# A change to a kernel

A Trainium2 kernel in Tile. Each change is traced through the code before it is run; then its result is given, and at the end why.

## The inputs

From the reference program:

~~~python
D_MODEL = 1024
BATCH = 1
SEQ = 512
DEPTH = 1
CHUNK = 64
Q_BLOCK = 128
N_HEADS_A = 4
HEAD_DIM_A = 128
D_QK_A = 2 * N_HEADS_A * HEAD_DIM_A
D_V_A = 2 * N_HEADS_A * HEAD_DIM_A
D_CONV = D_MODEL
CONV_WIDTH = 3
N_BUCKETS = 32
MAX_DISTANCE = 128
N_GROUPS = 4
EXPERTS_PER_GROUP = 8
N_EXPERTS = N_GROUPS * EXPERTS_PER_GROUP
TOP_K = 2
D_EXPERT = 512
MOE_BLOCK = 512
LN_EPS = 1e-5
RMS_EPS = 1e-6
DEEPNORM_ALPHA = (2.0 * DEPTH) ** 0.25
DEEPNORM_BETA = (8.0 * DEPTH) ** -0.25
N_IN = 2 * D_QK_A + D_V_A + 3 * D_CONV + 2 * D_MODEL
SPLITS = (D_QK_A, 2 * D_QK_A, 2 * D_QK_A + D_V_A,
          2 * D_QK_A + D_V_A + D_CONV, 2 * D_QK_A + D_V_A + 2 * D_CONV,
          2 * D_QK_A + D_V_A + 3 * D_CONV, 2 * D_QK_A + D_V_A + 3 * D_CONV + D_MODEL)
kernel_name = 'hybrid_diffattn_shortconv_hiermoe_deepnorm'
~~~

The reference program's inputs, by name, type and shape:

~~~text
x: float32 [1, 512, 1024]
ln_in_g: float32 [1024]
ln_in_b: float32 [1024]
w_in: float32 [1, 1024, 8192]
b_gate: float32 [1, 2, 1024]
lambda_q: float32 [1, 2, 128]
lambda_k: float32 [1, 2, 128]
subln_g: float32 [1, 256]
rel_bias: float32 [32, 4]
conv_w: float32 [1, 3, 1, 1024]
w_a_proj: float32 [1, 1024, 1024]
w_b_proj: float32 [1, 1024, 1024]
w_o: float32 [1, 1024, 1024]
ln1_g: float32 [1, 1024]
ln1_b: float32 [1, 1024]
w_group: float32 [1, 1024, 4]
b_group: float32 [1, 4]
w_sub: float32 [1, 4, 1024, 8]
b_sub: float32 [1, 4, 8]
w_gate_e: float32 [1, 32, 1024, 512]
w_up_e: float32 [1, 32, 1024, 512]
w_down_e: float32 [1, 32, 512, 1024]
ln2_g: float32 [1, 1024]
ln2_b: float32 [1, 1024]
~~~

## The kernel

This version passes the check below. Parts that the changes do not touch are left out, as marked.

~~~python
from contextlib import ExitStack
import numpy as np
import concourse.bass as bass
import concourse.tile as tile
from concourse import mybir
from concourse._compat import with_exitstack
from concourse.masks import make_identity
F32 = mybir.dt.float32
F32R = mybir.dt.float32r
BF = mybir.dt.bfloat16
I32 = mybir.dt.int32
AF = mybir.ActivationFunctionType
OP = mybir.AluOpType
AX = mybir.AxisListType
PE, ACT, DVE = mybir.EngineType.PE, mybir.EngineType.Activation, mybir.EngineType.DVE
PSUM = bass.MemoryType.PSUM
DRAM = bass.MemoryType.DRAM
S, D = 512, 1024
NT = S // 128
KC = D // 128
H = 4
NE, DE = 32, 512
ALPHA = 2.0 ** 0.25
# ... lines 24 to 26 left out
NPAGE = 22
NDIFF = 640
@with_exitstack
def block(ctx: ExitStack, tc, a, out, dump=None, stop=None):
    nc = tc.nc
    ctx.enter_context(tc.manual_schedule())
    pages = ctx.enter_context(tc.tile_pool(name="pages", bufs=NPAGE))
    small = ctx.enter_context(tc.tile_pool(name="small", bufs=1))
    work = ctx.enter_context(tc.tile_pool(name="work", bufs=2))
# ... lines 36 to 68 stand in the diff
    w_in = rows_of(a["w_in"][0])
    relb = small.tile([32, H], F32, name="relb")
    setup = page("setup")
# ... lines 72 to 77 left out
    def gb_load(name, g, b):
        t = page(name, (1, 2, D))
        nc.scalar.dma_start(t[:, 0], g)
        nc.scalar.dma_start(t[:, 1], b)
        return t
    gb_in = gb_load("gbr_in", *(a[n].rearrange("(o d) -> o d", o=1) for n in ("ln_in_g", "ln_in_b")))
    nc.scalar.dma_start(prm[0:16], a["b_gate"][0].rearrange("g (k p) -> (g k) p", p=128))
    nc.scalar.dma_start(prm[16:40], a["conv_w"][0].rearrange("w o (k p) -> (w o k) p", p=128))
# ... lines 86 to 97 stand in the diff
    class Unit:
        def __init__(self, src, name):
            self.src, self.name = src, name
        def load(self):
            self.raw = page("raw_" + self.name, (128, KC, 256))
            nc.sync.dma_start(self.raw, self.src)
# ... lines 104 to 116 left out
    wa, wb, wo = rows_of(a["w_a_proj"][0]), rows_of(a["w_b_proj"][0]), rows_of(a["w_o"][0])
# ... lines 118 to 134 left out
    class Experts:
        def __init__(self):
            self.free, self.next, self.tiles = 0, 0, {e: [] for e in range(NE)}
            up = lambda n: a[n][0].rearrange("e (k p) f -> e p k f", p=128)
            self.g, self.u, self.d = up("w_gate_e"), up("w_up_e"), up("w_down_e")
# ... lines 140 to 155 left out
    experts = Experts()
    ident = small.tile([128, 128], F32, name="ident")
    make_identity(nc, ident)
# ... lines 159 to 164 stand in the diff
    ps_pv = mix.enter_context(tc.tile_pool(name="ps_pv", bufs=1, space=PSUM))
    def load_gb(rows, name, pool, tag):
        pg = page(name, (128, 2, D))
        for j in range(2):
            for c in range(2):
                ps = pool.tile([128, 512], F32, name=tag)
                nc.tensor.matmul(ps, ones[0:1, :], rows[:, j, c * 512:(c + 1) * 512])
                nc.scalar.copy(pg[:, j, c * 512:(c + 1) * 512], ps)
        return pg[:, 0], pg[:, 1]
    g_in, b_in = load_gb(gb_in, "gb_in", ps_tp, "tp")
# ... lines 175 to 180 left out
    ps = ps_tp.tile([128, 512], F32, name="tp")
# ... lines 182 to 188 left out
    nc.vector.tensor_sub(lam2[:, 2:3], lam2[:, 1:2], lam2[:, 0:1])
    nc.vector.tensor_scalar(lam2[:, 3:4], lam2[:, 2:3], -LAM_INIT, None, op0=OP.add)
    nlam = small.tile([128, 1], F32, name="nlam")
# ... lines 192 to 197 stand in the diff
    utl = lambda k: UTL[k // 4][:, k % 4, :]
    def transpose_split(src, dst_h, dst_l, tt):
        for i in range(2):
            ps = ps_tp.tile([128, 512], F32, name="tp")
# ... lines 202 to 209 left out
    def tok_group(unit, lh, ll, tt, dst):
        ps = ps_mm.tile([128, 512], F32, name="mm")
        o = ps[:, 0:256]
        sl = slice(tt * 128, (tt + 1) * 128)
        for k in range(KC):
            nc.tensor.matmul(o, lh(k)[:, sl], unit.hi[:, k], start=(k == 0), stop=False)
            nc.tensor.matmul(o, ll(k)[:, sl], unit.hi[:, k], start=False, stop=False)
            nc.tensor.matmul(o, lh(k)[:, sl], unit.lo[:, k], start=False, stop=(k == KC - 1))
        dst(o)
# ... lines 219 to 237 stand in the diff
    prep(3, 3)
    v_group(0, 3)
    v_group(1, 2)
    v_group(1, 3)
    BT = page("bias_t", (128, H, 512))
    nc.vector.tensor_copy(relb_b, relb.unsqueeze(2).to_broadcast([32, H, 128]))
    def bias_tile(h):
        ps = ps_lg.tile([128, 2, 512], F32, name="lg")
        nc.tensor.matmul(ps[:, 0], relb_b[:, h], onehot[:, 0:512])
        nc.tensor.matmul(ps[:, 1, 0:128], relb_b[:, h], onehot[:, 512:640])
        bv = page(f"bv{h}", (128, 1024))
        nc.scalar.copy(bv[:, 0:640], ps.rearrange("p a b -> p (a b)")[:, 0:640])
        scr = dram.tile([128, NDIFF + 1], F32, name=f"scr{h}")
        nc.scalar.dma_start(scr[:, 0:NDIFF], bv[:, 0:NDIFF])
        skew = scr.rearrange("p c -> (p c)")[127:127 + 128 * NDIFF].rearrange("(p c) -> p c", c=NDIFF)
# ... lines 253 to 268 stand in the diff
            p = P[:, m, 0:W]
            nc.vector.scalar_tensor_tensor(p, lg[:, m, 0:W], SCALE, BT[:, h, 512 - W:512],
                                           op0=OP.mult, op1=OP.add)
# ... lines 272 to 277 stand in the diff
        nc.vector.scalar_tensor_tensor(P[:, 0, 0:W], P[:, 1, 0:W], sm[:, 5:6], P[:, 0, 0:W],
                                       op0=OP.mult, op1=OP.add)
        yield
# ... lines 281 to 306 stand in the diff
        def __init__(self):
            self.todo, self.run = [], []
        def step(self):
# ... lines 310 to 317 left out
    def col_group(unit, c, xh, xl, dst):
        ps = ps_mm.tile([128, 512], F32, name="mm")
        sl = slice(c * 128, (c + 1) * 128)
# ... lines 321 to 326 left out
    for tt in range(NT):
# ... lines 328 to 332 left out
    ui = 3
    for tt in range(NT):
# ... lines 335 to 337 left out
    ui = 4
    for h in range(H):
        qk[h] = page(f"qk{h}", (128, 4, 512))
        for kind in range(2):
# ... lines 342 to 348 left out
            ui += 1
        behind.todo += [(h, qb) for qb in range(NT)]
    if dump:
# ... lines 352 to 359 stand in the diff
            col_group(units[ui], c, uth, utl,
                      lambda o: nc.scalar.activation(m(k), o, AF.Sigmoid, bias=pcol[:, k:k + 1]))
            if c == 0:
                prep(ui + 3, ui + 2)
            behind.step()
        ui += 1
    while behind.run or behind.todo:
# ... lines 367 to 373 stand in the diff
            col_group(units[ui], c, oth, otl, lambda o: nc.vector.tensor_mul(m(k), o, m(k)))
# ... lines 375 to 384 stand in the diff
            nc.scalar.copy(T[:, c], o)
        def after_ch(c, o):
            k = 2 * j + c
# ... lines 388 to 395 left out
        def after_cb(c, o):
# ... lines 397 to 399 left out
            nc.scalar.copy(czh(k), y)
            nc.vector.tensor_sub(czl(k), y, czh(k).bitcast(F32))
        for fn in (after_cc, after_ch, after_cb):
            for c in range(2):
                col_group(units[ui], c, uth, utl, lambda o: fn(c, o))
# ... lines 405 to 414 stand in the diff
        for c in range(2):
            k = 2 * j + c
            col_group(units[ui], c, uth, utl,
# ... lines 418 to 421 left out
        for c in range(2):
            k = 2 * j + c
            def after_yb(o):
                nc.vector.tensor_mul(sb[c], o, sb[c])
                nc.vector.tensor_add(m(k), m(k), sb[c])
                nc.scalar.copy(mth(k), m(k))
                nc.vector.tensor_sub(mtl(k), m(k), mth(k).bitcast(F32))
            col_group(units[ui], c, czh, czl, after_yb)
            if c == 0:
                prep(ui + 3, ui + 2)
# ... lines 432 to 443 stand in the diff
                prep(ui + 4, ui + 3 if j else ui + 2)
            o_group(ui, j, tt)
        ui += 1
    prep(NU, NU)
    experts.load(5)
    iota1 = small.tile([128, 64], F32, name="iota1")
    nc.gpsimd.iota(iota1, pattern=[[1, 64]], base=1, channel_multiplier=0,
                   allow_small_or_imprecise_dtypes=True)
    desc = small.tile([128, NE], F32, name="desc")
    nc.gpsimd.iota(desc, pattern=[[-1, NE]], base=NE, channel_multiplier=0,
                   allow_small_or_imprecise_dtypes=True)
    tri = small.tile([128, 128], BF, name="tri")
    onesb = small.tile([128, 128], BF, name="onesb")
    nc.gpsimd.memset(onesb, 1.0)
    nc.gpsimd.affine_select(out=tri, in_=onesb, pattern=[[1, 128]], compare_op=OP.is_gt, fill=0.0,
                            base=0, channel_multiplier=-1)
# ... lines 460 to 485 stand in the diff
    RK = small.tile([128, NT, NE], F32, name="rk")
    G = small.tile([128, NT, NE], F32, name="g")
# ... lines 488 to 497 stand in the diff
            for k in range(4):
# ... lines 499 to 514 stand in the diff
        nc.vector.reduce_max(col(0), L[:, 0:4], axis=AX.X)
        nc.vector.tensor_scalar(col(1), col(0), -1.0, None, op0=OP.mult)
        nc.scalar.activation(t4, L[:, 0:4], AF.Exp, bias=col(1), accum_out=col(2))
        nc.vector.scalar_tensor_tensor(no, L[:, 0:4], col(0), desc[:, 0:4], op0=OP.is_equal, op1=OP.mult)
        nc.vector.reduce_max(col(3), no, axis=AX.X)
# ... lines 520 to 526 stand in the diff
        for i in range(2):
            nc.vector.reduce_max(col(4 + i), ms, axis=AX.X)
            nc.vector.scalar_tensor_tensor(ky, ms, col(4 + i), desc, op0=OP.is_equal, op1=OP.mult)
            nc.vector.reduce_max(col(6 + i), ky, axis=AX.X)
# ... lines 531 to 538 stand in the diff
        nc.tensor.matmul(rk[:, 0:NE], tri, mem, start=(tt == 0), stop=True)
        if tt == NT - 1:
# ... lines 541 to 549 stand in the diff
        nc.vector.reciprocal(col(11), col(10))
# ... lines 551 to 573 stand in the diff
    ps_cb = ctx.enter_context(tc.tile_pool(name="ps_cb", bufs=2, space=PSUM))
    ps_mi = ctx.enter_context(tc.tile_pool(name="ps_mi", bufs=1, space=PSUM))
    GU = [ps_gu.tile([128, 2, 2, 128], F32, name=f"gu{i}") for i in range(2)]
    Y = ps_y.tile([128, 4, 256], F32, name="y")
    for t in (*GU, Y):
# ... lines 579 to 586 stand in the diff
                                    op=OP.is_equal)
        for tt in range(NT):
            nc.vector.tensor_tensor(SG[:, tt], S_[:, tt].bitcast(F32),
                                    G[:, tt, 4 * g:4 * g + 4].unsqueeze(2).to_broadcast([128, 4, 64]),
                                    op=OP.mult)
        XG = page(f"xg{g}", (128, KC, 256))
        for k in range(KC):
            if k % 2 == 0:
                ps = ps_cb.tile([128, 512], F32, name="cb")
            o = ps[:, (k % 2) * 256:(k % 2) * 256 + 256]
            sl = slice(k * 128, (k + 1) * 128)
            for tt in range(NT):
                nc.tensor.matmul(o, part(XH, tt)[:, sl], S_[:, tt], start=(tt == 0), stop=False)
                nc.tensor.matmul(o, part(XL, tt)[:, sl], S_[:, tt], start=False, stop=(tt == NT - 1))
            if k % 2:
                (nc.scalar.copy if k % 4 == 1 else nc.vector.tensor_copy)(
                    XG[:, k - 1:k + 1], ps.rearrange("p (k s) -> p k s", k=2))
# ... lines 604 to 669 stand in the diff
                ps = ps_cb.tile([128, 512], F32, name="cb")
# ... lines 671 to 677 stand in the diff
                yield
    def advance(gen, n):
# ... lines 680 to 782 stand in the diff
            for i in range(4):
                t = page(f"lw{i}", (128, 2, 2, DE))
                nc.sync.dma_start(t[:, :, 0], experts.g[bass.ds(ev, 1), :, 2 * i:2 * i + 2])
                nc.sync.dma_start(t[:, :, 1], experts.u[bass.ds(ev, 1), :, 2 * i:2 * i + 2])
                pg.append(t)
            for i in range(2):
# ... lines 789 to 795 stand in the diff
            nc.vector.reduce_sum(gs, le, axis=AX.X)
            for tt in range(NT):
                F = page(f"lx{tt}")
                xt = F[:, 0:1024].rearrange("p (k s) -> p k s", k=KC)
                h = F[:, 1024:1536]
                ht = F[:, 1536:2048].rearrange("p (f s) -> p f s", f=4)
                for i in range(2):
                    ps = ps_cb.tile([128, 512], F32, name="cb")
                    for k in range(4):
                        sl = slice((4 * i + k) * 128, (4 * i + k + 1) * 128)
# ... lines 806 to 810 left out
                    ps = ps_cb.tile([128, 512], F32, name="cb")
# ... lines 812 to 818 left out
                ps = ps_mi.tile([128, 512], F32, name="mi")
# ... lines 820 to 822 left out
                for hf in range(2):
                    ps = ps_cb.tile([128, 512], F32, name="cb")
                    for f in range(4):
                        nc.tensor.matmul(ps, ht[:, f], pg[4 + f // 2][:, f % 2, hf * 512:(hf + 1) * 512],
                                         start=(f == 0), stop=(f == 3))
                    o = u(tt)[:, hf * 512:(hf + 1) * 512]
# ... lines 829 to 835 stand in the diff
    n = np.abs(rel)
    nf = np.maximum(n, 1).astype(np.float32)
# ... lines 838 to 854 left out
~~~

## The check

Each version is built for the chip and then run in the instruction-level simulator with its race detector on. The run must end, and the outputs must be finite and agree with the reference within bounds. A version can fail by a data race, a semaphore race, a deadlock, NaN or inf, wrong values, a read of memory that it has not written, or a refusal by the build. The simulator fills memory that was never written with NaN and refuses most reads of bytes that still belong to an earlier tile. Tile gives a tile its slot at its first write; tiles of one tag take their slots in the order in which the code first writes them, while other ready work may be reordered; a deadlock over slots is found when the kernel is built.

## Change 1, to the kernel above

~~~diff
--- before.py
+++ after.py
@@ -36,33 +36,44 @@
     dram = ctx.enter_context(tc.tile_pool(name="dram", bufs=1, space=DRAM))
     def page(name, shape=(128, 2048), dt=F32):
         return pages.tile(list(shape), dt, name=name, tag="pg")
+    class Late:
+        def __init__(self, name, dt):
+            self.name, self.dt, self.pages = name, dt, {}
+        def at(self, k):
+            i = k // 4
+            if i not in self.pages:
+                self.pages[i] = page(f"{self.name}{i}", (128, 4, S), self.dt)
+            return self.pages[i][:, k % 4, :]
     def rows_of(w):
         return w.rearrange("(k p) c -> p k c", p=128)
     def rsqrt(dst, src, eps, scale, name):
-        n = src.shape[1]
-        v = work.tile([128, n], F32, name=name + "_v")
-        i = work.tile([128, n], I32, name=name + "_i")
-        t = work.tile([128, n], F32, name=name + "_t")
+        v = work.tile([128, 1], F32, name=name + "_v")
+        i = work.tile([128, 1], I32, name=name + "_i")
+        t = work.tile([128, 1], F32, name=name + "_t")
         y = i.bitcast(F32)
         nc.vector.tensor_scalar(v, src, scale, eps, op0=OP.mult, op1=OP.add)
-        nc.vector.tensor_scalar(i, v.bitcast(I32), 1, None, op0=OP.logical_shift_right)
-        nc.vector.tensor_scalar(i, i, -1, 0x5F3759DF, op0=OP.mult, op1=OP.add)
-        for last in (False, False, True):
-            nc.vector.tensor_mul(t, y, y)
-            nc.vector.tensor_mul(t, t, v)
-            nc.vector.tensor_scalar(t, t, -0.5, 1.5, op0=OP.mult, op1=OP.add)
-            nc.vector.tensor_mul(dst if last else y, y, t)
-    def layer_norm(t, g, b, dst):
+        nc.vector.tensor_scalar(i, v.bitcast(I32), -0.5, float(0x5F3759DF), op0=OP.mult, op1=OP.add)
+        for three in (3.0, 12.0):
+            nc.vector.scalar_tensor_tensor(t, y, v, y, op0=OP.mult, op1=OP.mult)
+            nc.vector.scalar_tensor_tensor(y, t, -three, y, op0=OP.add, op1=OP.mult)
+        nc.vector.scalar_tensor_tensor(t, y, v, y, op0=OP.mult, op1=OP.mult)
+        nc.vector.tensor_scalar(t, t, -1.0 / 8192, 768.0 / 8192, op0=OP.mult, op1=OP.add)
+        nc.vector.tensor_mul(dst, y, t)
+    HALF = (slice(0, 512), slice(512, 1024))
+    def norm_stats(t):
         st = work.tile([128, 2, 6], F32, name="ln_st")
         mv = work.tile([128, 2], F32, name="ln_mv")
         rs = work.tile([128, 1], F32, name="ln_rs")
         for i in range(2):
-            nc.vector.bn_stats(st[:, i], t[:, i * 512:(i + 1) * 512])
+            nc.vector.bn_stats(st[:, i], t[:, HALF[i]])
         nc.vector.bn_aggr(mv, st)
         rsqrt(rs, mv[:, 1:2], 1e-5, 1.0, "ln")
-        nc.vector.tensor_scalar(dst, t, mv[:, 0:1], rs, op0=OP.subtract, op1=OP.mult)
-        nc.vector.tensor_mul(dst, dst, g)
-        nc.vector.tensor_add(dst, dst, b)
+        return mv[:, 0:1], rs
+    def layer_norm(t, g, b):
+        mu, rs = norm_stats(t)
+        for h in HALF:
+            nc.vector.scalar_tensor_tensor(t[:, h], t[:, h], mu, g[:, h], op0=OP.subtract, op1=OP.mult)
+            nc.vector.scalar_tensor_tensor(t[:, h], t[:, h], rs, b[:, h], op0=OP.mult, op1=OP.add)
     U = [page(f"u{i}", (128, 2, D)) for i in range(2)]
     u = lambda tt: U[tt // 2][:, tt % 2, :]
     x_rows = a["x"][0].rearrange("(t p) d -> t p d", p=128)
@@ -86,12 +97,13 @@
     nc.scalar.dma_start(prm[40:42], a["subln_g"].rearrange("o (k p) -> (o k) p", p=128))
     nc.scalar.dma_start(relb, a["rel_bias"])
     wr = small.tile([128, KC, 36], F32, name="wr")
-    rbias = small.tile([36, 1], F32, name="rbias")
+    rbias = small.tile([128, 36], F32, name="rbias")
+    rrow = small.tile([1, 36], F32, name="rrow")
     nc.gpsimd.dma_start(wr[:, :, 0:4], rows_of(a["w_group"][0]))
     for g in range(4):
         nc.gpsimd.dma_start(wr[:, :, 4 + 8 * g:12 + 8 * g], rows_of(a["w_sub"][0, g]))
-    nc.gpsimd.dma_start(rbias[0:4], a["b_group"].rearrange("o g -> g o"))
-    nc.gpsimd.dma_start(rbias[4:36], a["b_sub"][0].rearrange("g (s o) -> (g s) o", o=1))
+    nc.gpsimd.dma_start(rrow[:, 0:4], a["b_group"])
+    nc.gpsimd.dma_start(rrow[:, 4:36], a["b_sub"].rearrange("o g s -> o (g s)"))
     nc.scalar.dma_start(onehot, a["bucket_onehot"])
     nc.scalar.dma_start(lqk[:, 0], a["lambda_q"])
     nc.scalar.dma_start(lqk[:, 1], a["lambda_k"])
@@ -159,6 +171,7 @@
     ones = small.tile([128, 128], F32, name="ones")
     nc.gpsimd.memset(ones, 1.0)
     mix = ExitStack()
+    att = mix.enter_context(tc.tile_pool(name="att", bufs=2))
     ps_mm = mix.enter_context(tc.tile_pool(name="ps_mm", bufs=3, space=PSUM))
     ps_lg = mix.enter_context(tc.tile_pool(name="ps_lg", bufs=1, space=PSUM))
     ps_tp = mix.enter_context(tc.tile_pool(name="ps_tp", bufs=2, space=PSUM))
@@ -192,6 +205,9 @@
     ps = ps_tp.tile([128, 512], F32, name="tp")
     nc.tensor.matmul(ps[:, 0:1], ones[0:1, :], lam2[:, 3:4])
     nc.vector.tensor_copy(nlam, ps[:, 0:1])
+    ps = ps_tp.tile([128, 512], F32, name="tp")
+    nc.tensor.matmul(ps[:, 0:36], ones[0:1, :], rrow)
+    nc.vector.tensor_copy(rbias, ps[:, 0:36])
     UTH = [page(f"uth{i}", (128, 4, S), F32R) for i in range(2)]
     UTL = [page(f"utl{i}", (128, 4, S), F32R) for i in range(2)]
     uth = lambda k: UTH[k // 4][:, k % 4, :]
@@ -219,19 +235,19 @@
     def v_group(j, tt):
         tok_group(units[j], uth, utl, tt,
                   lambda o: nc.vector.tensor_copy(V[tt // 2][:, tt % 2, j * 256:(j + 1) * 256], o))
-    layer_norm(u(0), g_in, b_in, u(0))
+    layer_norm(u(0), g_in, b_in)
     prep(2, 1)
     transpose_split(u(0), UTH, UTL, 0)
-    layer_norm(u(1), g_in, b_in, u(1))
+    layer_norm(u(1), g_in, b_in)
     v_group(0, 0)
     transpose_split(u(1), UTH, UTL, 1)
     prep(2, 2)
     v_group(0, 1)
-    layer_norm(u(2), g_in, b_in, u(2))
+    layer_norm(u(2), g_in, b_in)
     v_group(1, 0)
     transpose_split(u(2), UTH, UTL, 2)
     v_group(1, 1)
-    layer_norm(u(3), g_in, b_in, u(3))
+    layer_norm(u(3), g_in, b_in)
     prep(3, 2)
     v_group(0, 2)
     transpose_split(u(3), UTH, UTL, 3)
@@ -253,16 +269,14 @@
         nc.scalar.dma_start(BT[:, h], skew[:, 0:512])
         nc.gpsimd.memset(BT[0:64, h, 448:512], NEG)
     qk = {}
-    OTH = [page(f"oth{i}", (128, 4, S), F32R) for i in range(2)]
-    OTL = [page(f"otl{i}", (128, 4, S), F32R) for i in range(2)]
-    oth = lambda k: OTH[k // 4][:, k % 4, :]
-    otl = lambda k: OTL[k // 4][:, k % 4, :]
+    OTH, OTL = Late("oth", F32R), Late("otl", F32R)
+    oth, otl = OTH.at, OTL.at
     def attention(h, qb):
         t = qk[h]
         W = (qb + 1) * 128
-        P = page(f"p{h}_{qb}", (128, 4, 512))
+        P = att.tile([128, 2, 512], F32, name="p", bufs=3)
         lg = ps_lg.tile([128, 2, 512], F32, name="lg")
-        sm = work.tile([128, 8], F32, name="sm", bufs=4)
+        sm = work.tile([128, 8], F32, name="sm", bufs=6)
         for m in range(2):
             nc.tensor.matmul(lg[:, m, 0:W], t[:, m, qb * 128:W], t[:, 2 + m, 0:W])
         for m in range(2):
@@ -272,6 +286,7 @@
             nc.vector.reduce_max(sm[:, m:m + 1], p, axis=AX.X)
             nc.vector.tensor_scalar(sm[:, m:m + 1], sm[:, m:m + 1], -1.0, None, op0=OP.mult)
             nc.scalar.activation(p, p, AF.Exp, bias=sm[:, m:m + 1], accum_out=sm[:, 2 + m:3 + m])
+        yield
         nc.vector.reciprocal(sm[:, 4:6], sm[:, 2:4])
         nc.vector.tensor_mul(sm[:, 5:6], sm[:, 5:6], nlam)
         nc.vector.tensor_scalar(P[:, 0, 0:W], P[:, 0, 0:W], sm[:, 4:5], None, op0=OP.mult)
@@ -281,26 +296,28 @@
         ps = ps_tp.tile([128, 512], F32, name="tp")
         for kt in range(qb + 1):
             nc.tensor.transpose(ps[:, kt * 128:(kt + 1) * 128], P[:, 0, kt * 128:(kt + 1) * 128], ident)
-        nc.scalar.copy(P[:, 2, 0:W], ps[:, 0:W])
+        pt = att.tile([128, 512], F32, name="pt")
+        nc.scalar.copy(pt[:, 0:W], ps[:, 0:W])
         yield
         pv = ps_pv.tile([128, 256], F32, name="pv")
         for kt in range(qb + 1):
-            nc.tensor.matmul(pv, P[:, 2, kt * 128:(kt + 1) * 128],
+            nc.tensor.matmul(pv, pt[:, kt * 128:(kt + 1) * 128],
                              V[kt // 2][:, kt % 2, h * 256:(h + 1) * 256],
                              start=(kt == 0), stop=(kt == qb))
-        nc.scalar.activation(P[:, 1, 0:256], pv, AF.Square, accum_out=sm[:, 6:7])
+        o = att.tile([128, 2, 256], F32, name="o")
+        nc.scalar.activation(o[:, 1], pv, AF.Square, accum_out=sm[:, 6:7])
         rsqrt(sm[:, 7:8], sm[:, 6:7], 1e-6, 1.0 / 256, "rms")
-        nc.vector.tensor_scalar(P[:, 3, 0:256], pv, sm[:, 7:8], None, op0=OP.mult)
+        nc.vector.tensor_scalar(o[:, 0], pv, sm[:, 7:8], None, op0=OP.mult)
         yield
         ps = ps_tp.tile([128, 512], F32, name="tp")
         sl = slice(qb * 128, (qb + 1) * 128)
         for c in range(2):
-            nc.tensor.transpose(ps[:, c * 128:(c + 1) * 128], P[:, 3, c * 128:(c + 1) * 128], ident)
+            nc.tensor.transpose(ps[:, c * 128:(c + 1) * 128], o[:, 0, c * 128:(c + 1) * 128], ident)
         for c in range(2):
-            o = ps[:, c * 128:(c + 1) * 128]
+            q = ps[:, c * 128:(c + 1) * 128]
             g = pcol[:, 40 + c:41 + c]
-            nc.scalar.activation(oth(2 * h + c)[:, sl], o, AF.Identity, scale=g)
-            nc.vector.scalar_tensor_tensor(otl(2 * h + c)[:, sl], o, g,
+            nc.scalar.activation(oth(2 * h + c)[:, sl], q, AF.Identity, scale=g)
+            nc.vector.scalar_tensor_tensor(otl(2 * h + c)[:, sl], q, g,
                                            oth(2 * h + c)[:, sl].bitcast(F32),
                                            op0=OP.mult, op1=OP.subtract)
     class Behind:
@@ -352,8 +369,8 @@
         for i in range(2):
             dump("v", V[i].rearrange("p t c -> p (t c)"), i)
             dump("uth", UTH[i].rearrange("p t c -> p (t c)").bitcast(F32), i)
-    M = [page(f"m{i}", (128, 4, S)) for i in range(2)]
-    m = lambda k: M[k // 4][:, k % 4, :]
+    M = Late("m", F32)
+    m = M.at
     for j in range(4):
         for c in range(2):
             k = 2 * j + c
@@ -367,7 +384,7 @@
         behind.step()
     if dump:
         for i in range(2):
-            dump("oth", OTH[i].rearrange("p t c -> p (t c)").bitcast(F32), i)
+            dump("oth", OTH.pages[i].rearrange("p t c -> p (t c)").bitcast(F32), i)
     for j in range(4):
         for c in range(2):
             k = 2 * j + c
@@ -375,10 +392,7 @@
             if c == 0:
                 prep(ui + 3, ui + 2)
         ui += 1
-    CZH = [page(f"czh{i}", (128, 4, S), F32R) for i in range(2)]
-    CZL = [page(f"czl{i}", (128, 4, S), F32R) for i in range(2)]
-    czh = lambda k: CZH[k // 4][:, k % 4, :]
-    czl = lambda k: CZL[k // 4][:, k % 4, :]
+    czh, czl = Late("czh", F32R).at, Late("czl", F32R).at
     for j in range(4):
         T = page(f"conv{j}", (128, 4, S))
         def after_cc(c, o):
@@ -405,10 +419,8 @@
                 if c == 0:
                     prep(ui + 3, ui + 2)
             ui += 1
-    MTH = [page(f"mth{i}", (128, 4, S), F32R) for i in range(2)]
-    MTL = [page(f"mtl{i}", (128, 4, S), F32R) for i in range(2)]
-    mth = lambda k: MTH[k // 4][:, k % 4, :]
-    mtl = lambda k: MTL[k // 4][:, k % 4, :]
+    mth, mtl = Late("mth", F32R).at, Late("mtl", F32R).at
+    gbr_1 = gb_load("gbr_1", a["ln1_g"], a["ln1_b"])
     for j in range(4):
         sbp = page(f"sb{j}", (128, 4, S))
         sb = [sbp[:, c] for c in range(2)]
@@ -432,12 +444,12 @@
         ui += 1
     if dump:
         for i in range(2):
-            dump("m", M[i].rearrange("p t c -> p (t c)"), i)
+            dump("m", M.pages[i].rearrange("p t c -> p (t c)"), i)
     def o_group(n, j, tt):
         dst = u(tt)[:, j * 256:(j + 1) * 256]
         tok_group(units[n], mth, mtl, tt,
                   lambda o: nc.vector.scalar_tensor_tensor(dst, dst, ALPHA, o, op0=OP.mult, op1=OP.add))
-    g1, b1 = load_gb(gb_load("gbr_1", a["ln1_g"], a["ln1_b"]), "gb_1", ps_tp, "tp")
+    g1, b1 = load_gb(gbr_1, "gb_1", ps_tp, "tp")
     for j in range(2):
         for tt in range(NT):
             if tt == 1:
@@ -460,26 +472,22 @@
     row = small.tile([128, 4], F32, name="row")
     nc.gpsimd.iota(row[:, 0:1], pattern=[[0, 1]], base=0, channel_multiplier=1,
                    allow_small_or_imprecise_dtypes=True)
-    slotc = small.tile([128, 2], F32, name="slotc")
-    for par, base in ((0, 0.0), (1, 32.0)):
-        r = row[:, 1:2]
-        nc.vector.tensor_scalar(r, row[:, 0:1], base, None, op0=OP.add)
-        for lim in (128.0, 64.0):
-            nc.vector.tensor_scalar(row[:, 2:3], r, lim, -lim, op0=OP.is_ge, op1=OP.mult)
-            nc.vector.tensor_add(r, r, row[:, 2:3])
-        nc.vector.tensor_scalar(slotc[:, par:par + 1], r, 1.0, None, op0=OP.add)
-    slot2 = small.tile([128, 2], F32, name="slot2")
-    nc.gpsimd.memset(slot2, 4.0 * S)
-    for p in range(2):
-        nc.gpsimd.tensor_copy(slot2[64 * p:64 * p + 64, p:p + 1], slotc[64 * p:64 * p + 64, 0:1])
-    selb = small.tile([NE, 4, 128], F32, name="selb")
-    nc.gpsimd.iota(selb, pattern=[[0, 4], [0, 128]], base=0, channel_multiplier=1,
+    slotc = small.tile([128, 4], F32, name="slotc")
+    slotd = small.tile([128, 2], F32, name="slotd")
+    for t, n in ((slotc, 4), (slotd, 2)):
+        for c in range(n):
+            r = t[:, c:c + 1]
+            nc.vector.tensor_scalar(r, row[:, 0:1], 1.0 - 32 * c, None, op0=OP.add)
+            nc.vector.tensor_scalar(row[:, 1:2], r, 1.0, 128.0, op0=OP.is_lt, op1=OP.mult)
+            nc.vector.tensor_add(r, r, row[:, 1:2])
+            if n == 2:
+                nc.vector.tensor_scalar(row[:, 1:2], r, 65.0, -64.0, op0=OP.is_ge, op1=OP.mult)
+                nc.vector.tensor_add(r, r, row[:, 1:2])
+    slot4 = lambda c: slotc[:, c:c + 1]
+    slot2 = lambda c: slotd[:, c % 2:c % 2 + 1]
+    iota65 = small.tile([128, 128], F32, name="iota65")
+    nc.gpsimd.iota(iota65, pattern=[[1, 128]], base=65, channel_multiplier=0,
                    allow_small_or_imprecise_dtypes=True)
-    for c in range(4):
-        for p in range(4):
-            if (p - c) % 4 >= 2:
-                o = selb[:, c, p * 32:(p + 1) * 32]
-                nc.vector.tensor_scalar(o, o, -1.0, None, op0=OP.add)
     XH = [page(f"xh{i}", (128, 2, D), F32R) for i in range(2)]
     XL = [page(f"xl{i}", (128, 2, D), F32R) for i in range(2)]
     part = lambda t, tt: t[tt // 2][:, tt % 2, :]
@@ -488,10 +496,9 @@
     MEM = small.tile([128, NT, NE], BF, name="mem")
     RKT = small.tile([NE, S], F32R, name="rkt")
     CNT = small.tile([1, NE + 1], I32, name="cnt")
-    def router(tt):
+    rows, gates = {}, {}
+    def turn_x(tt):
         x2 = u(tt)
-        nc.scalar.copy(part(XH, tt), x2)
-        nc.vector.tensor_sub(part(XL, tt), x2, part(XH, tt).bitcast(F32))
         xt = page(f"xt{tt}", (128, 2, KC, 128))[:, 0]
         for i in range(2):
             ps = ps_tp.tile([128, 512], F32, name="tp")
@@ -499,16 +506,18 @@
                 nc.tensor.transpose(ps[:, k * 128:(k + 1) * 128],
                                     x2[:, (i * 4 + k) * 128:(i * 4 + k + 1) * 128], ident)
             nc.scalar.copy(xt[:, 4 * i:4 * i + 4], ps.rearrange("p (k t) -> p k t", k=4))
-        lgt = ps_pv.tile([128, 256], F32, name="pv")
+        nc.scalar.copy(part(XH, tt), x2)
+        nc.gpsimd.tensor_sub(part(XL, tt), x2, part(XH, tt).bitcast(F32))
+        nc.scalar.activation(x2, x2, AF.Copy, scale=ALPHA)
+        rows[tt] = xt
+    def gate(tt):
+        xt = rows.pop(tt)
+        lg = ps_pv.tile([128, 256], F32, name="pv")
         for k in range(KC):
-            nc.tensor.matmul(lgt[0:36, 0:128], wr[:, k, :], xt[:, k, :], start=(k == 0), stop=(k == KC - 1))
-        ls = work.tile([36, 128], F32, name="ls", bufs=1)
-        nc.vector.tensor_scalar(ls, lgt[0:36, 0:128], rbias, None, op0=OP.add)
-        ps = ps_tp.tile([128, 512], F32, name="tp")
-        nc.tensor.transpose(ps[:, 0:36], ls, ident[0:36, 0:36])
+            nc.tensor.matmul(lg[:, 0:36], xt[:, k, :], wr[:, k, :], start=(k == 0), stop=(k == KC - 1))
         L = work.tile([128, 36], F32, name="L", bufs=1)
-        nc.vector.tensor_copy(L, ps[:, 0:36])
-        w = work.tile([128, 16], F32, name="rw", bufs=1)
+        nc.vector.tensor_add(L, lg[:, 0:36], rbias)
+        w = work.tile([128, 16], F32, name="rw")
         col = lambda i: w[:, i:i + 1]
         t4 = work.tile([128, 4], F32, name="t4", bufs=1)
         no = work.tile([128, 4], F32, name="no", bufs=1)
@@ -520,7 +529,7 @@
         nc.vector.tensor_scalar(no, desc[:, 0:4], col(3), NEG, op0=OP.not_equal, op1=OP.mult)
         ms = work.tile([128, NE], F32, name="ms", bufs=1)
         ky = work.tile([128, NE], F32, name="ky", bufs=1)
-        oh = [work.tile([128, NE], F32, name=f"oh{i}", bufs=1) for i in range(2)]
+        oh = [work.tile([128, NE], F32, name=f"oh{i}") for i in range(2)]
         nc.vector.tensor_add(ms.rearrange("p (g s) -> p g s", g=4),
                              L[:, 4:36].rearrange("p (g s) -> p g s", g=4),
                              no.unsqueeze(2).to_broadcast([128, 4, 8]))
@@ -531,8 +540,12 @@
             nc.vector.tensor_scalar(oh[i], desc, col(6 + i), None, op0=OP.is_equal)
             if i == 0:
                 nc.vector.scalar_tensor_tensor(ms, oh[0], 3 * NEG, ms, op0=OP.mult, op1=OP.add)
+        nc.vector.tensor_add(MEM[:, tt, :], oh[0], oh[1])
+        gates[tt] = w, oh
+    def rank(tt):
+        w, oh = gates.pop(tt)
+        col = lambda i: w[:, i:i + 1]
         mem = MEM[:, tt, :]
-        nc.vector.tensor_add(mem, oh[0], oh[1])
         rk = ps_pv.tile([128, 256], F32, name="pv")
         for i in range(tt):
             nc.tensor.matmul(rk[:, 0:NE], onesb, MEM[:, i, :], start=(i == 0), stop=False)
@@ -541,9 +554,13 @@
             ct = ps_tp.tile([128, 512], F32, name="tp")
             for i in range(NT):
                 nc.tensor.matmul(ct[0:1, 0:NE], onesb[:, 0:1], MEM[:, i, :], start=(i == 0), stop=(i == NT - 1))
+        nc.vector.scalar_tensor_tensor(RK[:, tt, :], rk[:, 0:NE], 1.0, mem, op0=OP.add, op1=OP.mult)
+        if tt == NT - 1:
             nc.vector.tensor_copy(CNT[:, 0:NE], ct[0:1, 0:NE])
             nc.vector.reduce_max(CNT[:, NE:NE + 1], CNT[:, 0:NE], axis=AX.X)
-        nc.vector.scalar_tensor_tensor(RK[:, tt, :], rk[:, 0:NE], 1.0, mem, op0=OP.add, op1=OP.mult)
+        ps = ps_tp.tile([128, 512], F32, name="tp")
+        nc.tensor.transpose(ps[0:NE, 0:128], RK[:, tt, :], ident)
+        nc.scalar.copy(RKT[:, tt * 128:(tt + 1) * 128], ps[0:NE, 0:128])
         nc.vector.tensor_sub(col(8), col(5), col(4))
         nc.scalar.activation(col(9), col(8), AF.Exp)
         nc.vector.scalar_tensor_tensor(col(10), col(9), 1.0, col(2), op0=OP.add, op1=OP.mult)
@@ -551,23 +568,35 @@
         nc.vector.tensor_mul(col(12), col(11), col(9))
         nc.vector.tensor_scalar(G[:, tt, :], oh[0], col(11), None, op0=OP.mult)
         nc.vector.scalar_tensor_tensor(G[:, tt, :], oh[1], col(12), G[:, tt, :], op0=OP.mult, op1=OP.add)
-        ps = ps_tp.tile([128, 512], F32, name="tp")
-        nc.tensor.transpose(ps[0:NE, 0:128], RK[:, tt, :], ident)
-        nc.scalar.copy(RKT[:, tt * 128:(tt + 1) * 128], ps[0:NE, 0:128])
-        nc.scalar.activation(x2, x2, AF.Copy, scale=ALPHA)
-    for tt in range(NT):
-        for j in range(2):
-            o_group(ui + j, 2 + j, tt)
-        layer_norm(u(tt), g1, b1, u(tt))
-        if dump:
-            dump("x2", u(tt), tt)
-        router(tt)
+    for t in range(NT + 2):
+        if t < NT:
+            for j in range(2):
+                o_group(ui + j, 2 + j, t)
+        if 1 <= t <= NT:
+            turn_x(t - 1)
+        if 2 <= t <= NT + 1:
+            rank(t - 2)
+        if t < NT:
+            layer_norm(u(t), g1, b1)
+            if dump:
+                dump("x2", u(t), t)
+        if 1 <= t <= NT:
+            gate(t - 1)
     experts.load(8)
     if dump:
         dump("rk", RK.rearrange("p t e -> p (t e)"), 0)
         dump("g", G.rearrange("p t e -> p (t e)"), 0)
         dump("cnt", CNT, 0)
     mix.close()
+    mw = ctx.enter_context(tc.tile_pool(name="mw", bufs=2))
+    selb = mw.tile([NE, 4, 128], F32, name="selb", bufs=1)
+    nc.gpsimd.iota(selb, pattern=[[0, 4], [0, 128]], base=0, channel_multiplier=1,
+                   allow_small_or_imprecise_dtypes=True)
+    for c in range(4):
+        for p in range(4):
+            if (p - c) % 4 >= 2:
+                o = selb[:, c, p * 32:(p + 1) * 32]
+                nc.gpsimd.tensor_scalar(o, o, -1.0, None, op0=OP.add)
     ps_gu = ctx.enter_context(tc.tile_pool(name="ps_gu", bufs=1, space=PSUM))
     ps_y = ctx.enter_context(tc.tile_pool(name="ps_y", bufs=1, space=PSUM))
     ps_t = ctx.enter_context(tc.tile_pool(name="ps_t", bufs=1, space=PSUM))
@@ -579,8 +608,8 @@
         nc.vector.memset(t, 0.0)
     disp = {}
     def dispatch(g):
-        S_ = work.tile([128, NT, 4, 64], F32R, name="S", bufs=1)
-        SG = work.tile([128, NT, 4, 64], F32, name="SG", bufs=1)
+        S_ = mw.tile([128, NT, 4, 64], F32R, name="S", bufs=1)
+        SG = mw.tile([128, NT, 4, 64], F32, name="SG", bufs=1)
         for tt in range(NT):
             nc.vector.tensor_tensor(S_[:, tt], iota1.unsqueeze(1).to_broadcast([128, 4, 64]),
                                     RK[:, tt, 4 * g:4 * g + 4].unsqueeze(2).to_broadcast([128, 4, 64]),
@@ -604,66 +633,62 @@
         ps = ps_mi.tile([128, 512], F32, name="mi")
         for tt in range(NT):
             nc.tensor.matmul(ps[:, 0:256], ones, SG[:, tt], start=(tt == 0), stop=(tt == NT - 1))
-        WR = work.tile([128, 4, 64], F32, name="WR")
+        WR = mw.tile([128, 4, 64], F32, name="WR")
         nc.scalar.copy(WR, ps[:, 0:256].rearrange("p (e s) -> p e s", e=4))
         disp[g] = XG, WR
-    def gate_up(e):
+    def up_round(gu, x, pg):
+        for k in range(KC):
+            for j in range(4):
+                nc.tensor.matmul(gu[32 * j:32 * j + 32], x(k),
+                                 pg[k // 2][:, k % 2, :, j * 128:(j + 1) * 128],
+                                 start=(k == 0), stop=(k == KC - 1))
+    def down_round(y, r, ht, pg):
+        for f in range(4):
+            for p in range(4):
+                c = (p - r) % 4
+                nc.tensor.matmul(y(c)[32 * p:32 * p + 32], ht[:, f],
+                                 pg[4 + f // 2][:, f % 2, c * 256:(c + 1) * 256],
+                                 start=(f == 0), stop=(f == 3))
+    def count(e, engines=(PE, ACT, DVE)):
+        return nc.values_load(CNT[0:1, e:e + 1], engines=engines, min_val=0, max_val=S,
+                              skip_runtime_bounds_check_because="a count of at most S tokens")
+    def gate_up(e, n):
         XG, _ = disp[e // 4]
         gu = GU[e % 2]
         pg = experts.tiles[e]
-        n = nc.tensor.value_load(CNT[0:1, e:e + 1], min_val=0, max_val=S)
-        def go(q):
-            s0 = (e % 4) * 64 + q * 32
-            for k in range(KC):
-                for j in range(4):
-                    nc.tensor.matmul(gu[32 * j:32 * j + 32, q], XG[:, k, s0:s0 + 32],
-                                     pg[k // 2][:, k % 2, :, j * 128:(j + 1) * 128],
-                                     start=(k == 0), stop=(k == KC - 1))
-        go(0)
+        x = lambda q: lambda k: XG[:, k, (e % 4) * 64 + q * 32:(e % 4) * 64 + q * 32 + 32]
+        up_round(gu[:, 0], x(0), pg)
         with tc.If(n > 32):
-            go(1)
-        sil = work.tile([128, 2, 128], F32, name="sil")
-        h = work.tile([128, 2, 128], F32, name="h")
+            up_round(gu[:, 1], x(1), pg)
+        sil = mw.tile([128, 2, 128], F32, name="sil")
+        h = mw.tile([128, 2, 128], F32, name="h")
         nc.scalar.activation(sil, gu[:, :, 0, :], AF.Silu)
         nc.vector.tensor_mul(h, sil, gu[:, :, 1, :])
-        return n, h
+        return h
     def turn(e, h):
         _, WR = disp[e // 4]
-        ps = ps_t.tile([128, 2, 128], F32, name="t")
+        ps = ps_t.tile([128, 4, 128], F32, name="t")
         for q in range(2):
             nc.tensor.transpose(ps[:, q], h[:, q], ident)
-        ht = work.tile([128, 2, 4, 32], F32, name="ht")
-        for q in range(2):
-            nc.vector.tensor_mul(ht[:, q], ps[:, q].rearrange("p (j s) -> p j s", j=4),
-                                 WR[:, e % 4, q * 32:(q + 1) * 32].unsqueeze(1).to_broadcast([128, 4, 32]))
+        ht = mw.tile([128, 2, 4, 32], F32, name="ht")
+        nc.vector.tensor_mul(ht, ps[:, 0:2].rearrange("p q (j s) -> p q j s", j=4),
+                             WR[:, e % 4].rearrange("p (q s) -> p q s", q=2).unsqueeze(2)
+                             .to_broadcast([128, 2, 4, 32]))
         return ht
-    def down(e, n, ht):
-        pg = experts.tiles[e]
-        def go(q):
-            r = 2 * (e % 2) + q
-            for f in range(4):
-                for p in range(4):
-                    c = (p - r) % 4
-                    nc.tensor.matmul(Y[32 * p:32 * p + 32, c], ht[:, q, f],
-                                     pg[4 + f // 2][:, f % 2, c * 256:(c + 1) * 256],
-                                     start=(f == 0), stop=(f == 3))
-        go(0)
-        with tc.If(n > 32):
-            go(1)
-    def slot_rows(pr):
-        sel = work.tile([NE, 4, 128], F32R, name="sel", bufs=1)
-        nc.vector.tensor_scalar(sel, selb, float(2 * pr), None, op0=OP.is_equal)
-        ST = page(f"st{pr}", (128, 4, S), F32R)
+    def slot_rows(name, make_sel, slots, base):
+        sel = mw.tile([NE, 4, 128], F32R, name="sel", bufs=1)
+        make_sel(sel)
+        ST = page("st" + name, (128, 4, S), F32R)
         for c in range(4):
             ps = ps_mi.tile([128, 512], F32, name="mi")
             nc.tensor.matmul(ps, sel[:, c], RKT)
-            nc.vector.tensor_scalar(ST[:, c], ps, slotc[:, c % 2:c % 2 + 1], None, op0=OP.is_equal)
+            nc.vector.tensor_scalar(ST[:, c], ps, base, slots(c), op0=OP.subtract, op1=OP.is_equal)
         return ST
     def halves(pr):
         YS = page(f"ys{pr}", (128, 2, 4, 256), F32R)
         nc.scalar.copy(YS[:, 0], Y)
         nc.vector.tensor_sub(YS[:, 1], Y, YS[:, 0].bitcast(F32))
-        return YS
+        return YS[:, 0], YS[:, 1]
     def combine(ST, YS):
         for tt in range(NT):
             for hf in range(2):
@@ -671,7 +696,7 @@
                 for c in range(2):
                     for i in range(2):
                         nc.tensor.matmul(ps[:, c * 256:(c + 1) * 256],
-                                         ST[:, 2 * hf + c, tt * 128:(tt + 1) * 128], YS[:, i, 2 * hf + c],
+                                         ST[:, 2 * hf + c, tt * 128:(tt + 1) * 128], YS[i][:, 2 * hf + c],
                                          start=(i == 0), stop=(i == 1))
                 o = u(tt)[:, hf * 512:(hf + 1) * 512]
                 nc.vector.tensor_add(o, o, ps)
@@ -680,103 +705,104 @@
         for _ in range(n):
             if gen is None or next(gen, "end") == "end":
                 return
-    def overflow(e, base, R, F, so, sg, wo_, sel):
+    def overflow(e, n):
         pg = experts.tiles[e]
-        mine = lambda t, tt: t[:, tt, e:e + 1].to_broadcast([128, 64])
-        xg = F[0:64, 0:1024]
-        xt = F[:, 1024:1536].rearrange("p (k s) -> p k s", k=KC)
-        h = F[:, 1536:1792]
-        ht = F[:, 1792:2048].rearrange("p (q s) -> p q s", q=2)
-        nc.vector.tensor_scalar(F[:, 1536:1600], iota1, float(base), None, op0=OP.add)
-        for tt in range(NT):
-            nc.vector.tensor_tensor(so[:, tt], F[:, 1536:1600], mine(RK, tt), op=OP.is_equal)
-            nc.vector.tensor_tensor(sg[:, tt], so[:, tt].bitcast(F32), mine(G, tt), op=OP.mult)
+        mine = lambda t: t[:, :, e:e + 1].to_broadcast([128, NT, 128])
+        so = mw.tile([128, NT, 128], F32R, name=f"so{e}", tag="S", bufs=1)
+        sg = mw.tile([128, NT, 128], F32, name=f"sg{e}", tag="SG", bufs=1)
+        wo_ = mw.tile([128, 128], F32, name="wo", bufs=1)
+        nc.vector.tensor_tensor(so, iota65.unsqueeze(1).to_broadcast([128, NT, 128]), mine(RK), op=OP.is_equal)
+        F = page(f"ovf{e}")
+        xg = F[:, 0:1024]
+        xt = F[:, 1024:2048].rearrange("p (k s) -> p k s", k=KC)
         for hf in range(2):
             ps = ps_cb.tile([128, 512], F32, name="cb")
-            sl = slice(hf * 512, (hf + 1) * 512)
             for tt in range(NT):
-                nc.tensor.matmul(ps[0:64], so[:, tt], part(XH, tt)[:, sl], start=(tt == 0), stop=False)
-                nc.tensor.matmul(ps[0:64], so[:, tt], part(XL, tt)[:, sl], start=False, stop=(tt == NT - 1))
-            nc.scalar.copy(xg[:, sl], ps[0:64])
+                nc.tensor.matmul(ps, so[:, tt], part(XH, tt)[:, HALF[hf]], start=(tt == 0), stop=False)
+                nc.tensor.matmul(ps, so[:, tt], part(XL, tt)[:, HALF[hf]], start=False, stop=(tt == NT - 1))
+            nc.scalar.copy(xg[:, HALF[hf]], ps)
+        nc.vector.tensor_tensor(sg, so.bitcast(F32), mine(G), op=OP.mult)
+        ST = slot_rows(f"o{e}", lambda sel: nc.vector.tensor_scalar(
+            sel, row[0:NE, 0:1].unsqueeze(2).to_broadcast([NE, 4, 128]), float(e), None,
+            op0=OP.is_equal), slot4, 64.0)
+        for i in range(2):
+            ps = ps_cb.tile([128, 512], F32, name="cb")
+            for k in range(4):
+                nc.tensor.transpose(ps[:, k * 128:(k + 1) * 128],
+                                    xg[:, (4 * i + k) * 128:(4 * i + k + 1) * 128], ident)
+            nc.scalar.copy(xt[:, 4 * i:4 * i + 4], ps.rearrange("p (k s) -> p k s", k=4))
         ps = ps_mi.tile([128, 512], F32, name="mi")
         for tt in range(NT):
-            nc.tensor.matmul(ps[:, 0:64], ones, sg[:, tt], start=(tt == 0), stop=(tt == NT - 1))
-        nc.scalar.copy(wo_, ps[:, 0:64])
-        ps = ps_cb.tile([128, 512], F32, name="cb")
-        for k in range(KC):
-            nc.tensor.transpose(ps[:, k * 64:(k + 1) * 64], xg[:, k * 128:(k + 1) * 128], ident[0:64, 0:64])
-        nc.vector.tensor_copy(xt, ps.rearrange("p (k s) -> p k s", k=KC))
-        gu = ps_mi.tile([128, 512], F32, name="mi").rearrange("p (g f) -> p g f", g=2)
-        for k in range(KC):
-            for p in range(2):
-                nc.tensor.matmul(gu[64 * p:64 * p + 64], xt[:, k],
-                                 pg[k // 2][:, k % 2, :, p * 256:(p + 1) * 256],
-                                 start=(k == 0), stop=(k == KC - 1))
-        nc.scalar.activation(h, gu[:, 0], AF.Silu)
-        nc.vector.tensor_mul(h, h, gu[:, 1])
-        ps = ps_t.tile([128, 2, 128], F32, name="t")
-        for q in range(2):
-            nc.tensor.transpose(ps[:, q], h[:, q * 128:(q + 1) * 128], ident)
-        for q in range(2):
-            nc.vector.tensor_mul(ht[:, q].rearrange("p (j s) -> p j s", j=2),
-                                 ps[:, q].rearrange("p (j s) -> p j s", j=2),
-                                 wo_.unsqueeze(1).to_broadcast([128, 2, 64]))
-        y = ps_mi.tile([128, 512], F32, name="mi")
-        for f in range(4):
-            for p in range(2):
-                nc.tensor.matmul(y[64 * p:64 * p + 64], ht[:, f % 2, 64 * (f // 2):64 * (f // 2) + 64],
-                                 pg[4 + f // 2][:, f % 2, p * 512:(p + 1) * 512],
-                                 start=(f == 0), stop=(f == 3))
-        nc.scalar.copy(R[:, 2], y)
-        nc.vector.tensor_sub(R[:, 3], y, R[:, 2].bitcast(F32))
-        nc.vector.tensor_scalar(sel[:, 0], selb[:, 3, 0:1].to_broadcast([NE, 128]), float(e), None,
-                                op0=OP.is_equal)
-        ps = ps_mi.tile([128, 512], F32, name="mi")
-        nc.tensor.matmul(ps, sel[:, 0], RKT)
-        for p in range(2):
-            nc.vector.tensor_scalar(R[:, p], ps, slot2[:, p:p + 1], float(base), op0=OP.subtract,
-                                    op1=OP.is_equal)
-        for tt in range(NT):
-            for p in range(2):
-                ps = ps_cb.tile([128, 512], F32, name="cb")
-                for i in range(2):
-                    nc.tensor.matmul(ps, R[:, p, tt * 128:(tt + 1) * 128], R[:, 2 + i],
-                                     start=(i == 0), stop=(i == 1))
-                o = u(tt)[:, p * 512:(p + 1) * 512]
-                nc.vector.tensor_add(o, o, ps)
+            nc.tensor.matmul(ps[:, 0:128], ones, sg[:, tt], start=(tt == 0), stop=(tt == NT - 1))
+        nc.scalar.copy(wo_, ps[:, 0:128])
+        x = lambda r: lambda k: xt[:, k, 32 * r:32 * r + 32]
+        up_round(GU[0][:, 0], x(0), pg)
+        for r in range(1, 4):
+            with tc.If(n > 64 + 32 * r):
+                up_round(GU[r // 2][:, r % 2], x(r), pg)
+        sil = F[:, 0:512].rearrange("p (q s) -> p q s", q=4)
+        h = F[:, 512:1024].rearrange("p (q s) -> p q s", q=4)
+        for i in range(2):
+            q = slice(2 * i, 2 * i + 2)
+            nc.scalar.activation(sil[:, q], GU[i][:, :, 0, :], AF.Silu)
+            nc.vector.tensor_mul(h[:, q], sil[:, q], GU[i][:, :, 1, :])
+        ps = ps_t.tile([128, 4, 128], F32, name="t")
+        for r in range(4):
+            nc.tensor.transpose(ps[:, r], h[:, r], ident)
+        ht = F[:, 0:512].rearrange("p (q j s) -> p q j s", q=4, j=4)
+        nc.vector.tensor_mul(ht, ps.rearrange("p q (j s) -> p q j s", j=4),
+                             wo_.rearrange("p (q s) -> p q s", q=4).unsqueeze(2).to_broadcast([128, 4, 4, 32]))
+        ys = []
+        for i in range(2):
+            ps = ps_cb.tile([128, 512], F32, name="cb")
+            nc.vector.memset(ps, 0.0)
+            ys.append(ps.rearrange("p (c d) -> p c d", c=2))
+        y = lambda c: ys[c // 2][:, c % 2]
+        down_round(y, 0, ht[:, 0], pg)
+        for r in range(1, 4):
+            with tc.If(n > 64 + 32 * r):
+                down_round(y, r, ht[:, r], pg)
+        YS = [mw.tile([128, 4, 256], F32R, name=f"ys{t}{e}", tag=t, bufs=1) for t in ("S", "SG")]
+        for i in range(2):
+            c = slice(2 * i, 2 * i + 2)
+            nc.scalar.copy(YS[0][:, c], ys[i])
+            nc.vector.tensor_sub(YS[1][:, c], ys[i], YS[0][:, c].bitcast(F32))
+        advance(combine(ST, YS), 9)
     dispatch(0)
     adding = None
+    n = count(0)
     for e in range(NE):
-        n, h = gate_up(e)
+        nn = count(e + 1) if e + 1 < NE else None
+        h = gate_up(e, n)
         advance(adding, 4)
         ht = turn(e, h)
         advance(adding, 8)
-        down(e, n, ht)
-        n = nc.values_load(CNT[0:1, e:e + 1], engines=(PE, ACT, DVE), min_val=0, max_val=S)
-        with tc.If(n > 64):
-            room = (page(f"ovr{e}", (128, 4, 512), F32R), page(f"ovf{e}"),
-                    work.tile([128, NT, 64], F32R, name="so", bufs=1),
-                    work.tile([128, NT, 64], F32, name="sg", bufs=1),
-                    work.tile([128, 64], F32, name="wo", bufs=1),
-                    work.tile([NE, 4, 128], F32R, name="sel", bufs=1))
-            overflow(e, 64, *room)
-            with tc.If(n > 128):
-                overflow(e, 128, *room)
+        pg = experts.tiles[e]
+        y = lambda c: Y[:, c]
+        down_round(y, 2 * (e % 2), ht[:, 0], pg)
+        with tc.If(n > 32):
+            down_round(y, 2 * (e % 2) + 1, ht[:, 1], pg)
+            with tc.If(n > 64):
+                overflow(e, n)
+        n = nn
         experts.done(e)
         if e % 2:
-            adding = combine(slot_rows(e // 2), halves(e // 2))
+            pr = e // 2
+            ST = slot_rows(str(pr), lambda sel: nc.vector.tensor_scalar(
+                sel, selb, float(2 * pr), None, op0=OP.is_equal), slot2, 0.0)
+            adding = combine(ST, halves(pr))
         if e % 4 == 3 and e + 1 < NE:
             dispatch(e // 4 + 1)
     advance(adding, 8)
     n = nc.values_load(CNT[0:1, NE:NE + 1], min_val=0, max_val=S)
     with tc.If(n > 192):
-        nth = work.tile([128, 1], F32, name="nth", bufs=1)
+        nth = mw.tile([128, 1], F32, name="nth", bufs=1)
         lrow = page("lrow", (128, 16, 128))
         late, le = (lrow[:, i].rearrange("p (t e) -> p t e", e=NE) for i in range(2))
         oh = lrow[:, 2, 0:NE]
         nc.vector.memset(nth, float(NE + 1))
         nc.vector.scalar_tensor_tensor(late, RK, 192.5, G, op0=OP.is_gt, op1=OP.mult)
-        identr = work.tile([128, 128], F32R, name="identr", bufs=1)
+        identr = mw.tile([128, 128], F32R, name="identr", bufs=1)
         nc.vector.tensor_copy(identr, ident)
         with tc.For_i(0, NE, 1) as ev:
             pg = []
@@ -789,7 +815,7 @@
                 t = page(f"lw{4 + i}", (128, 2, D))
                 nc.sync.dma_start(t, experts.d[bass.ds(ev, 1), :, 2 * i:2 * i + 2])
                 pg.append(t)
-            gs = work.tile([128, NT], F32, name="gs", bufs=1)
+            gs = mw.tile([128, NT], F32, name="gs", bufs=1)
             nc.vector.tensor_scalar(nth, nth, -1.0, None, op0=OP.add)
             nc.vector.tensor_scalar(oh, desc, nth, None, op0=OP.is_equal)
             nc.vector.tensor_tensor(le, late, oh.unsqueeze(1).to_broadcast([128, NT, NE]), op=OP.mult)
@@ -829,7 +855,7 @@
                     nc.vector.tensor_add(o, o, ps)
     g2, b2 = load_gb(gb_load("gbr_2", a["ln2_g"], a["ln2_b"]), "gb_2", ps_cb, "cb")
     for tt in range(NT):
-        layer_norm(u(tt), g2, b2, u(tt))
+        layer_norm(u(tt), g2, b2)
         nc.sync.dma_start(out[0, tt * 128:(tt + 1) * 128], u(tt))
 def t5_onehot():
     rel = np.arange(NDIFF, dtype=np.int32) - (S - 1)
~~~

### Trace

1. Hunks in order.
 - `Late` allocates pages on first use. `rsqrt` and `layer_norm` are rewritten.
 - `rbias` becomes [128,36], filled through `rrow` and a PE broadcast.
 - Pool `att` holds `p` (3 bufs), `pt` and `o` (2 each). `attention` gains one yield.
 - OTH, OTL, M, CZ and MT become `Late`, and `gbr_1` loads earlier.
 - Slot constants become `slotc`, `slotd` and `iota65`.
 - The router splits into `turn_x`, `gate` and `rank`, skewed over NT+2 trips.
 - Pool `mw` replaces the MoE part of `work`.
 - `gate_up`, `down` and `overflow` are restructured. `overflow` handles 128 slots at once, nested under `n > 32` and `n > 64`.

2. rsqrt. Does the scaled Newton iteration still give 1/sqrt(v)? Seed: `-0.5*bits + 0x5F3759DF`, computed in fp32. The rounding moves only low seed bits.
 - Trip 1: t = v·y², y becomes (t−3)y, which is −2·y1.
 - Trip 2: t = 4·v·y1², (t−12)·(−2·y1) = 16·y2.
 - Last: t = 256·v·y2², scaled to (3−v·y2²)/32. Times 16·y2 this is y2(3−v·y2²)/2.

 That is the exact Newton step. Both callers pass [128,1] sources.

3. layer_norm: `(t-mu)*g`, then `*rs + b`, per 512 half. Statistics are taken before the first write, and `mu` and `rs` live in `work` tiles. The algebra equals the old form.

4. `rrow`: `b_group` is 2-D with leading 1 and `b_sub` is [1,4,8], so both loads fill [1,4] and [1,32]. The matmul of `ones[0:1,:]` with `rrow` fills `ps[:, 0:36]`, which DVE copies. All 36 columns are written before `gate` reads `rbias`.

5. `att` lifetimes. `p` is written in stage 0 and last read by the transposes in stage 2. Its three buffers cover stages 0, 1 and 2 if one generator starts per step. `pt` spans stages 2–3, `o` 3–4, and `sm` 0–3 with six buffers. The body of `Behind.step` is left out; nothing printed starts more than one per step. The old columns P[:,2] and P[:,3] are replaced consistently by `pt` and `o[:, 0]`. `q` renames the PSUM slice, so `o` is not shadowed.

6. `Late` pages: `at(k)` creates page k//4 once. OTH is written by heads 0–1 (page 0) and 2–3 (page 1), for every qb, before the drain loop `while behind.run or behind.todo` ends and `col_group(..., oth, otl, ...)` reads it. M is written by the Sigmoid before `tensor_mul(m(k), o, m(k))`. MT is written in `after_yb` and read in `o_group`.

7. Does early `gbr_1` overfill 22 pages? For j=2: U 2, UT 4, M 2, CZ 4, MT 4, gbr 1, sb 1 make 18. Reading `prep` as exclusive bounds, which `prep(NU, NU)` supports, adds about five unit pages, giving 23. The next split then waits for a page. The current unit's c=1 matmuls are independent of that split: they read `czh` and this unit, and `ps_mm` has three buffers. They run on PE, finish, and release the unit's pages. This is a stall, not a cycle. The `prep` body is left out, so this is the less certain point.

8. Router order. At t=1: o_group(1), turn_x(0), layer_norm(1), gate(0). At t=2: o_group(2), turn_x(1), rank(0), layer_norm(2), gate(1). At t=5: rank(3) only. `rank(tt)` needs MEM[0..tt], all written by earlier gates. `rw` and `oh` have two buffers with at most one pair pending. In `turn_x` the XH copy, the XL subtraction on GpSimd and the in-place ALPHA scaling follow the transposes of the unscaled x2. Tile orders that WAR across engines, and GpSimd touches only SBUF.

9. `gate` logits: lhsT `xt[:, k, :]` [128,128], rhs `wr[:, k, :]` [128,36], out [128,36]. `tensor_add` takes one PSUM input, satisfying the Trainium skill's PSUM page, which allows VectorE at most one tensor input from PSUM.

10. Space: `att` is 12288+4096+4096 = 20480 bytes. `mw` is S 4096, SG 4096, WR, sil, h and ht 2048 each, selb 2048, sel 2048, wo 512, identr 512 and small change: about 21.5 KB, after `att` closes. The old version held in `work` the same tiles plus `so`, `sg` and `ls`, with `selb` in `small`. New small items (`iota65` 512, bias about 290, doubled `oh` 256) are less than the removed 2048+512. The total does not grow. PSUM: gu 2, y 2, t 1 (4×128×4 = 2048 bytes), cb 2, mi 1 = 8 banks.

11. Slot maps. `slotc[P,c]` = ((P−32c) mod 128)+1, checked at P=0, c=1: −31 becomes 97. `slotd` folds that to 1..64: 97 becomes 33, which is round 1's first slot. `down_round` puts round r at c=(p−r)%4, so P−32c gives 32r plus the row. Overflow subtracts base 64, matching `iota65` values 65..192. The late path starts above 192.5, so no token is lost or doubled.

12. Overflow. `up_round` writes GU's four (i, q) places. Skipped rounds keep finite old values, since GU is memset first; their `wo_` is zero. `ys` banks are memset, and a skipped `down_round` leaves zero. The PSUM page says a first matmul clears bits over bank × quadrant, not data. Within one round each quadrant p has one c, and rounds run in order, so no open group is damaged.

 F reuse: `sil` overwrites `xg` after its transposes, and `ht` overwrites `sil` after `h` is made. `YS` takes tags S and SG (4096 bytes each) after the last readers of `so` and `sg`. `ps_cb` gives its third tile only after the YS copies read `ys`; those copies precede `combine`. No cycle.

13. `n`/`nn`: `count(e+1)` is read while e is used, and the last trip gives None with no further use. `adding` gets 4+8 advances, finishing its 8 yields before Y is rewritten and before overflow's own `combine` touches u. In `turn`, 4-D operands [128,2,4,32] match on all three sides. Whether the builder accepts the new keyword of `values_load` is not shown.

14. Weighing: no numeric, ordering or layout fault appears. The riskiest new accesses are the extra `gbr_1` page, closed by the independent c=1 `col_group(units[ui], c, czh, czl, after_yb)`, and the shared S/SG tags in `overflow`, closed by their readers preceding `YS`. The forecast is a pass, with residual risk in slot pressure and builder checks.

Verdict before the run: it passes the check (chance of passing: 75 in 100).

### Result

The version passed the check.

## Why change 1 passed

A near version deadlocked:

~~~text
DeadlockException: Deadlock detected!
Tile ovf0_4955 (needed by I-4933, BassTileConditionalBlock from kernel.py::783) is waiting for a slot of tag 'pg' of pool 'pages' (bufs=22); only 20 of that tag's slots are held (by u0_68, u1_69, we0_0_4059, we0_1_4062, we0_2_4065, we0_3_4068, we0_4_4071, we0_5_4683, we1_0_4685, we1_1_4688, we1_2_4691, we1_3_4694, we1_4_4697, we1_5_4699, we2_0_4701, xg0_4753, xh0_4109, xh1_4110, xl0_4111, xl1_4112), but this control-flow block can't start until as many are free as its body uses.
If the tiles on a line above must be live at the same time, raise bufs= for their tag or give some of them another tag.
  line 877, in kernel: with tile.TileContext(nc) as tc:
~~~

From that version to this one:

~~~diff
--- before.py
+++ after.py
@@ -689,5 +689,5 @@
         nc.scalar.copy(YS[:, 0], Y)
         nc.vector.tensor_sub(YS[:, 1], Y, YS[:, 0].bitcast(F32))
-        return YS
+        return YS[:, 0], YS[:, 1]
     def combine(ST, YS):
         for tt in range(NT):
@@ -697,5 +697,5 @@
                     for i in range(2):
                         nc.tensor.matmul(ps[:, c * 256:(c + 1) * 256],
-                                         ST[:, 2 * hf + c, tt * 128:(tt + 1) * 128], YS[:, i, 2 * hf + c],
+                                         ST[:, 2 * hf + c, tt * 128:(tt + 1) * 128], YS[i][:, 2 * hf + c],
                                          start=(i == 0), stop=(i == 1))
                 o = u(tt)[:, hf * 512:(hf + 1) * 512]
@@ -763,9 +763,9 @@
             with tc.If(n > 64 + 32 * r):
                 down_round(y, r, ht[:, r], pg)
-        YS = page(f"yso{e}", (128, 2, 4, 256), F32R)
+        YS = [mw.tile([128, 4, 256], F32R, name=f"ys{t}{e}", tag=t, bufs=1) for t in ("S", "SG")]
         for i in range(2):
             c = slice(2 * i, 2 * i + 2)
-            nc.scalar.copy(YS[:, 0, c], ys[i])
-            nc.vector.tensor_sub(YS[:, 1, c], ys[i], YS[:, 0, c].bitcast(F32))
+            nc.scalar.copy(YS[0][:, c], ys[i])
+            nc.vector.tensor_sub(YS[1][:, c], ys[i], YS[0][:, c].bitcast(F32))
         advance(combine(ST, YS), 9)
     dispatch(0)
~~~

The place that the near version shows to be tight is the page budget of the overflow block. The near version's message states the rule: a control-flow block "can't start until as many are free as its body uses". It lists 20 of the 22 `pg` slots held: u 2, first expert 6, second expert 6, third expert 1, `xg0` 1, xh 2 and xl 2. Two remain.

The near version's body took three pages: `F = page(f"ovf{e}")`, the `ST` page inside `slot_rows`, and `YS = page(f"yso{e}", ...)`. Three do not fit, so the block waited for a slot that nothing would release.

This version's line `YS = [mw.tile([128, 4, 256], F32R, ..., tag=t, bufs=1) for t in ("S", "SG")]` drops the third page. The body then needs exactly two. Each half is 4096 bytes, the size of a dispatch tile `S_` or `SG`, so the two slots do not grow. `so` and `sg` hold those tags earlier in the body, and all their readers come before the first write of `YS`. `combine` reads `YS[i][:, 2 * hf + c]` to match.

The kernel before the change also took two pages there, `ovr` and `ovf`.

On a chip. No chip run of this version is shown, and a pass in the simulator leaves that open.

The trace in hindsight. The forecast was right, but the deciding count was not made. Step 12 cleared the S/SG reuse and step 14 named it as a risk. That closes the danger of the chosen home for `YS`, but no step counted the `pg` pages that the block needs at entry: two here, against two free in the near version's listing.

Step 7 applied slot pressure elsewhere, and its sum of 18 recounts correctly. 

Steps 5 and 7 rested on left-out bodies (`Behind.step`, `prep`). The pass settles step 7's doubt over the early `gbr_1` page and step 13's over the keyword of `values_load`, both for the build only.

To carry over. When a change rewrites the body of a conditional block, count the slots of each tag that the whole body first writes, at most the tag's `bufs`, and compare them with what is still free at its entry, because Tile needs that many before the block starts.
